# Split the first recurrent-input weight load and its derived sums into halves, so the first products start earlier

A Trainium2 kernel in raw Bass, reviewed for correctness before it was run.

## The reference

~~~python
import math
import jax, jax.numpy as jnp
from jax import lax
import numpy as np
D_MODEL = 1024
BATCH = 1
SEQ = 256
DEPTH = 1
D_RNN = 1024
RNN_BLOCKS = 16
RNN_BLOCK = D_RNN // RNN_BLOCKS
CONV_W = 4
RGLRU_C = 8.0
N_HEADS = 8
HEAD_DIM = 64
V_DIM = 2 * HEAD_DIM
ATT_QK = N_HEADS * 2 * HEAD_DIM
ATT_V = N_HEADS * V_DIM
Q_BLOCK = 128
N_BRANCH = 2
D_IN = 2 * D_RNN + 2 * ATT_QK + ATT_V + N_BRANCH * D_MODEL
NUM_BUCKETS = 32
MAX_EXACT = NUM_BUCKETS // 2
MAX_DISTANCE = 128
N_EXPERTS = 32
TOP_K = 4
D_FF = D_MODEL
SWIGLU_LIMIT = 7.0
SWIGLU_ALPHA = 1.702
MOE_BLOCK = 128
EPS = 1e-6
NEG_INF = -1e30
kernel_name = 'hybrid_rglru_diffattn_moe_block'
def rms_norm(x, g):
    xf = x.astype(jnp.float32)
    y = xf * lax.rsqrt(jnp.mean(xf * xf, axis=-1, keepdims=True) + EPS)
    return (y * g.astype(jnp.float32)).astype(x.dtype)
def lambda_init(layer):
    return 0.8 - 0.6 * math.exp(-0.3 * layer)
def rel_bucket(q_pos, k_pos):
    n = jnp.maximum(q_pos[:, None] - k_pos[None, :], 0)
    nf = jnp.maximum(n, MAX_EXACT).astype(jnp.float32)
    large = MAX_EXACT + (jnp.log(nf / MAX_EXACT) / math.log(MAX_DISTANCE / MAX_EXACT) * (NUM_BUCKETS - MAX_EXACT)).astype(jnp.int32)
    large = jnp.minimum(large, NUM_BUCKETS - 1)
    return jnp.where(n < MAX_EXACT, n, large)
def _lru_combine(c1, c2):
    a1, b1 = c1
    a2, b2 = c2
    return a1 * a2, a2 * b1 + b2
def rglru_branch(xr, gate, conv_w, conv_b, w_a, b_a, w_x, b_x, lru_lambda):
    B, S, _ = xr.shape
    xc = lax.conv_general_dilated(xr, conv_w[:, None, :].astype(xr.dtype), window_strides=(1,), padding=[(CONV_W - 1, 0)], dimension_numbers=('NWC', 'WIO', 'NWC'), feature_group_count=D_RNN) + conv_b
    xb = xc.reshape(B, S, RNN_BLOCKS, RNN_BLOCK)
    r = jax.nn.sigmoid(jnp.einsum('bsnc,ncd->bsnd', xb, w_a) + b_a).reshape(B, S, D_RNN)
    i = jax.nn.sigmoid(jnp.einsum('bsnc,ncd->bsnd', xb, w_x) + b_x).reshape(B, S, D_RNN)
    log_a = -RGLRU_C * r.astype(jnp.float32) * jax.nn.softplus(-lru_lambda.astype(jnp.float32))
    a = jnp.exp(log_a)
    mult = jnp.sqrt(-jnp.expm1(2.0 * log_a))
    u = mult * (i * xc).astype(jnp.float32)
    _, h = lax.associative_scan(_lru_combine, (a, u), axis=1)
    return h.astype(xr.dtype) * jax.nn.gelu(gate, approximate=True)
def diff_attention(q, k, v, lam, lam_init, subln_g, rel_table):
    B, S = q.shape[0], q.shape[1]
    qt = q.transpose(3, 0, 2, 1, 4)
    kt = k.transpose(3, 0, 2, 1, 4)
    vt = v.transpose(0, 2, 1, 3)
    k_pos = jnp.arange(S, dtype=jnp.int32)
    scale = HEAD_DIM ** -0.5
    def block(blk):
        start = blk * Q_BLOCK
        qb = lax.dynamic_slice_in_dim(qt, start, Q_BLOCK, axis=3)
        q_pos = start + jnp.arange(Q_BLOCK, dtype=jnp.int32)
        bias = rel_table[rel_bucket(q_pos, k_pos)].transpose(2, 0, 1).astype(jnp.float32)
        mask = k_pos[None, :] <= q_pos[:, None]
        s = jnp.einsum('nbhqd,nbhkd->nbhqk', qb, kt).astype(jnp.float32) * scale + bias
        p = jax.nn.softmax(jnp.where(mask, s, NEG_INF), axis=-1)
        w = p[0] - lam * p[1]
        return jnp.einsum('bhqk,bhkd->bhqd', w.astype(v.dtype), vt)
    o = lax.map(block, jnp.arange(S // Q_BLOCK, dtype=jnp.int32))
    o = o.transpose(1, 0, 3, 2, 4).reshape(B, S, N_HEADS, V_DIM)
    o = rms_norm(o, subln_g) * (1.0 - lam_init)
    return o.reshape(B, S, ATT_V)
def moe_ffn(h, w_router, b_router, w_gate_e, b_gate_e, w_up_e, b_up_e, w_down_e, b_down_e):
    B, S, D = h.shape
    T = B * S
    TK = T * TOP_K
    xt = h.reshape(T, D)
    logits = (xt @ w_router + b_router).astype(jnp.float32)
    top_val, top_idx = lax.top_k(logits, TOP_K)
    weights = jax.nn.softmax(top_val, axis=-1)
    flat_e = top_idx.reshape(-1)
    flat_tok = jnp.arange(TK, dtype=jnp.int32) // TOP_K
    flat_w = weights.reshape(-1)
    order = jnp.argsort(flat_e)
    s_e, s_tok, s_w = flat_e[order], flat_tok[order], flat_w[order]
    counts = jnp.bincount(flat_e, length=N_EXPERTS)
    starts = jnp.cumsum(counts) - counts
    padded = (counts + MOE_BLOCK - 1) // MOE_BLOCK * MOE_BLOCK
    ends_p = jnp.cumsum(padded)
    starts_p = ends_p - padded
    dest = starts_p[s_e] + (jnp.arange(TK, dtype=jnp.int32) - starts[s_e])
    n_blocks = TK // MOE_BLOCK + N_EXPERTS
    P = n_blocks * MOE_BLOCK
    slot_tok = jnp.full((P,), T, dtype=jnp.int32).at[dest].set(s_tok)
    slot_w = jnp.zeros((P,), jnp.float32).at[dest].set(s_w)
    block_expert = jnp.minimum(jnp.searchsorted(ends_p, jnp.arange(n_blocks, dtype=jnp.int32) * MOE_BLOCK, side='right'), N_EXPERTS - 1)
    x_slots = xt.at[slot_tok].get(mode='fill', fill_value=0).reshape(n_blocks, MOE_BLOCK, D)
    def expert_block(args):
        xb, e = args
        g = xb @ w_gate_e[e] + b_gate_e[e]
        u = xb @ w_up_e[e] + b_up_e[e]
        g = jnp.minimum(g, SWIGLU_LIMIT)
        u = jnp.clip(u, -SWIGLU_LIMIT, SWIGLU_LIMIT)
        act = (u + 1.0) * (g * jax.nn.sigmoid(SWIGLU_ALPHA * g))
        return act @ w_down_e[e] + b_down_e[e]
    y_slots = lax.map(expert_block, (x_slots, block_expert)).reshape(P, D)
    y = jnp.zeros((T, D), h.dtype).at[slot_tok].add(slot_w[:, None].astype(h.dtype) * y_slots, mode='drop')
    return y.reshape(B, S, D)
def setup_inputs(seed: int = 0) -> dict:
    key = jax.random.key(seed)
    ks = jax.random.split(key, 32)
    L = DEPTH
    def nrm(k, shape, scale):
        return jax.random.normal(k, shape, jnp.float32) * scale
    a0 = jax.random.uniform(ks[9], (L, D_RNN), jnp.float32, 0.9, 0.999)
    return {
        'x': nrm(ks[0], (BATCH, SEQ, D_MODEL), 1.0),
        'norm_mix_g': 1.0 + nrm(ks[1], (L, D_MODEL), 0.05),
        'w_in': nrm(ks[2], (L, D_MODEL, D_IN), D_MODEL ** -0.5),
        'conv_w': nrm(ks[3], (L, CONV_W, D_RNN), CONV_W ** -0.5),
        'conv_b': nrm(ks[4], (L, D_RNN), 0.02),
        'w_rg_a': nrm(ks[5], (L, RNN_BLOCKS, RNN_BLOCK, RNN_BLOCK), RNN_BLOCK ** -0.5),
        'b_rg_a': nrm(ks[6], (L, RNN_BLOCKS, RNN_BLOCK), 0.02),
        'w_rg_x': nrm(ks[7], (L, RNN_BLOCKS, RNN_BLOCK, RNN_BLOCK), RNN_BLOCK ** -0.5),
        'b_rg_x': nrm(ks[8], (L, RNN_BLOCKS, RNN_BLOCK), 0.02),
        'lru_lambda': jnp.log(a0) - jnp.log1p(-a0),
        'diff_lambda_q1': nrm(ks[10], (L, HEAD_DIM), 0.1),
        'diff_lambda_k1': nrm(ks[11], (L, HEAD_DIM), 0.1),
        'diff_lambda_q2': nrm(ks[12], (L, HEAD_DIM), 0.1),
        'diff_lambda_k2': nrm(ks[13], (L, HEAD_DIM), 0.1),
        'subln_g': 1.0 + nrm(ks[14], (L, V_DIM), 0.05),
        'rel_bias_table': nrm(ks[15], (NUM_BUCKETS, N_HEADS), 0.3),
        'w_proj_rnn': nrm(ks[16], (L, D_RNN, D_MODEL), D_RNN ** -0.5),
        'w_proj_att': nrm(ks[17], (L, ATT_V, D_MODEL), ATT_V ** -0.5),
        'w_out': nrm(ks[18], (L, D_MODEL, D_MODEL), D_MODEL ** -0.5),
        'norm_ffn_g': 1.0 + nrm(ks[19], (L, D_MODEL), 0.05),
        'w_router': nrm(ks[20], (L, D_MODEL, N_EXPERTS), D_MODEL ** -0.5),
        'b_router': nrm(ks[21], (L, N_EXPERTS), 0.01),
        'w_gate_e': nrm(ks[22], (L, N_EXPERTS, D_MODEL, D_FF), D_MODEL ** -0.5),
        'b_gate_e': nrm(ks[23], (L, N_EXPERTS, D_FF), 0.02),
        'w_up_e': nrm(ks[24], (L, N_EXPERTS, D_MODEL, D_FF), D_MODEL ** -0.5),
        'b_up_e': nrm(ks[25], (L, N_EXPERTS, D_FF), 0.02),
        'w_down_e': nrm(ks[26], (L, N_EXPERTS, D_FF, D_MODEL), D_FF ** -0.5),
        'b_down_e': nrm(ks[27], (L, N_EXPERTS, D_MODEL), 0.02),
        'norm_final_g': 1.0 + nrm(ks[28], (D_MODEL,), 0.05),
    }
def reference(x, norm_mix_g, w_in, conv_w, conv_b, w_rg_a, b_rg_a, w_rg_x, b_rg_x, lru_lambda, diff_lambda_q1, diff_lambda_k1, diff_lambda_q2, diff_lambda_k2, subln_g, rel_bias_table, w_proj_rnn, w_proj_att, w_out, norm_ffn_g, w_router, b_router, w_gate_e, b_gate_e, w_up_e, b_up_e, w_down_e, b_down_e, norm_final_g):
    B, S, D = x.shape
    o0 = 0
    o1 = o0 + D_RNN
    o2 = o1 + D_RNN
    o3 = o2 + ATT_QK
    o4 = o3 + ATT_QK
    o5 = o4 + ATT_V
    for l in range(DEPTH):
        h = rms_norm(x, norm_mix_g[l])
        proj = h @ w_in[l]
        xr, gr = proj[..., o0:o1], proj[..., o1:o2]
        q = proj[..., o2:o3].reshape(B, S, N_HEADS, 2, HEAD_DIM)
        k = proj[..., o3:o4].reshape(B, S, N_HEADS, 2, HEAD_DIM)
        v = proj[..., o4:o5].reshape(B, S, N_HEADS, V_DIM)
        gates = jax.nn.sigmoid(proj[..., o5:].reshape(B, S, N_BRANCH, D_MODEL))
        y_rnn = rglru_branch(xr, gr, conv_w[l], conv_b[l], w_rg_a[l], b_rg_a[l], w_rg_x[l], b_rg_x[l], lru_lambda[l])
        lam_init = lambda_init(l)
        lam = (jnp.exp(jnp.sum(diff_lambda_q1[l].astype(jnp.float32) * diff_lambda_k1[l].astype(jnp.float32)))
               - jnp.exp(jnp.sum(diff_lambda_q2[l].astype(jnp.float32) * diff_lambda_k2[l].astype(jnp.float32))) + lam_init)
        y_att = diff_attention(q, k, v, lam, lam_init, subln_g[l], rel_bias_table)
        merged = gates[..., 0, :] * (y_rnn @ w_proj_rnn[l]) + gates[..., 1, :] * (y_att @ w_proj_att[l])
        x = x + merged @ w_out[l]
        hf = rms_norm(x, norm_ffn_g[l])
        x = x + moe_ffn(hf, w_router[l], b_router[l], w_gate_e[l], b_gate_e[l], w_up_e[l], b_up_e[l], w_down_e[l], b_down_e[l])
    return rms_norm(x, norm_final_g)
_drawn_inputs = setup_inputs
def setup_inputs(seed=0):
    import zlib
    import numpy as np
    out = dict(_drawn_inputs(seed))
    spreads = {}
    factors = {'b_rg_a': 20.541,
     'b_rg_x': 14.037,
     'diff_lambda_q1': 4.374,
     'b_gate_e': 6.717,
     'b_up_e': 8.0,
     'b_down_e': 6.354,
     'b_router': 2.73}
    for name, (base, spread) in spreads.items():
        noise = np.random.default_rng([zlib.crc32(name.encode()), seed]).standard_normal(out[name].shape)
        drawn = base * np.exp(spread * noise) if base else spread * noise
        out[name] = __import__('jax').numpy.asarray(drawn.astype(out[name].dtype))
    for name, factor in factors.items():
        out[name] = (out[name] * factor).astype(out[name].dtype)
    return out
~~~

## The kernel before

This version passed the check below.

Parts that the change does not touch are left out, as marked.

~~~python
import math
from contextlib import ExitStack
import numpy as np
import concourse.bass as bass
from concourse import mybir
F32 = mybir.dt.float32
BF16 = mybir.dt.bfloat16
I32 = mybir.dt.int32
ALU = mybir.AluOpType
ACT = mybir.ActivationFunctionType
AX_X = mybir.AxisListType.X
P = 128
D = 1024
KC = D // P
T = 256
TT = T // P
H = 8
HD = 64
VD = 128
RB = 64
NBUCKET = 32
NE = 32
TOPK = 4
JB = 64
JOBS = 48
MORE = JOBS - NE
AHEAD = 5
BODY = 2
RING = 5
HALVES = 2
WARM = 11
CH = 512
HALF = CH // 2
NQ = 2
HEAD_ROWS = 32
GATE_BANKS = [0, 2, 3, 4, 5, 6, 7, 1]
KQ = KC // NQ
DIFFS = 384
EPS = 1e-6
NEG = -1e30
LIMIT = 7.0
SWIGLU_ALPHA = 1.702
RGLRU_C = 8.0
LAM_INIT = 0.8 - 0.6 * math.exp(-0.3 * 0)
GELU_A = 0.044715
GELU_B = math.sqrt(2.0 / math.pi)
V_CONVW, V_CONVB, V_BA, V_BX, V_LAM, V_SUB, V_FFN = 0, 32, 40, 48, 56, 64, 65
NV = 73
COLUMN = {"xr": 0, "gr": D, "q": 2 * D, "k": 3 * D, "v": 4 * D, "g0": 5 * D, "g1": 6 * D}
BLOCKED = ["k", "gr", "g0", "g1", "prnn", "patt"]
STREAM = [(m, c) for m in ["xr", "v", "q"] for c in range(D // CH)]
XR_ORDER = (0, 2, 4, 1, 3, 6, 5)
CONV_ORDER = (2, 3, 0, 1)
UNITS = [("xr", 0, n) for n in XR_ORDER]
UNITS += [(m, c, b) for m, c in STREAM[2:] for b in range(4 if m == "v" else 2)]
UNITS += [(m, 0, n) for m in BLOCKED for n in range(7)]
SUMS_OF_XR, PARTS_OF_XR = 5, 6
SUMS_OF_VALUE, PARTS_OF_VALUE = SUMS_OF_XR + 4, PARTS_OF_XR + 7
PIECES = [(0, 0, CH), (0, CH, CH), (1, 0, CH), (1, CH, CH // 2), (1, CH + CH // 2, CH // 2)]
def unit(name, n=0):
    return [i for i, (m, _, _) in enumerate(UNITS) if m == name][n]
def xr_done(n):
    return XR_ORDER.index(n) + 1
def block_done(j, n):
    return unit(BLOCKED[j], n) + 1
def block_out(j, n):
    return unit("k") + (2 * j + n if j < 4 else 4 + j + n)
def block_sums(j, n):
    return SUMS_OF_VALUE + 4 * j + n
# ... lines 70 to 74 left out
    for m in range(DIFFS):
        n = T - 1 - m
        if n < 0:
            b = NBUCKET
        elif n < half:
            b = n
        else:
            b = min(half + int(math.log(n / half) / math.log(128 / half) * half), NBUCKET - 1)
        out[b, m] = 1.0
    return out
SIGNALS = """gain_then_block_21_loaded rows_turned rows_ready x_0_then_block_11_loaded x_1_then_block_12_loaded first_then_block_22_loaded vectors_loaded
gate_inputs_loaded conv_swapped_mid conv_swapped_high bias_tables_loaded
lambda_vectors_loaded bias_tile_loaded last_steps_loaded first_steps_loaded steps_ahead_loaded late_tables_loaded
final_norm_loaded
fourth_then_early_quarter_loaded first_quarters_used  x_again_loaded residual_copied out_stored
warm_tile_ready identity_ready constants_ready bias_rows_cleared bias_row_terms triangle_ready job_tiles_cleared
token_sums_ready x_squared x_ms x_std x_normed norm_turned norm_low_ready norm_high_ready
sums_ready parts_ready bias_vector_done lambda_sums_ready lambda_exps_ready softplus_in
softplus_exp softplus_ready conv_ready gates_done gates_out decay_ready multiplier_in
multiplier_ready scan_ready gelu_square gelu_in tanh_ready rnn_ready
scores_done scores_ready exps_done weights_ready weights_turned weights_out head_done head_out
heads_squared heads_summed heads_scaled heads_std att_ready merged mixed
unit_done unit_out prnn_gated out_loaded_0 out_loaded_1 out_done router_scaled
mixed_squared mixed_ms mixed_std ffn_turned ffn_low_out ffn_high_out
logits_done top_ready route_exps mask_ready slots_done slot_columns_ready early_selection counts_done overflow_ready ends_done
# ... lines 100 to 102 left out
JOB_SIGNALS = """selection gathered_low gathered_high input_low input_high expert_onehot gate_done gate_clamped
sigmoid gate_ready up_done up_clamped activation activation_turned activation_out weighted_selection
scatter_turned scatter_ready half_used down_done output_half_out output_out last_high_out scattered""".split()
def hybrid_block(nc, A, out):
    with ExitStack() as ctx:
        def sb(name, shape, dt=F32):
            return ctx.enter_context(nc.sbuf_tensor(name, shape, dt))
        def sem(name):
            return ctx.enter_context(nc.semaphore(name))
        WG = sb("w_gate_sb", [P, KC, D])
        WU = sb("w_up_sb", [P, KC, D])
        WD = sb("w_down_sb", [P, KC, D])
# ... lines 115 to 199 left out
        edge = [ctx.enter_context(nc.psum_tensor(f"bank{i}", [P, 512], F32)) for i in (0, 1)]
        both = [ctx.enter_context(nc.psum_tensor(f"banks{i}", [P, 2, 512], F32)) for i in (2, 4)]
        last = [ctx.enter_context(nc.psum_tensor(f"bank{i}", [P, 512], F32)) for i in (6, 7)]
# ... lines 203 to 205 left out
        def quarters(ps):
            return ps[:, :].rearrange("p (a b) -> p a b", a=4)
        def by_step(src):
            return src.rearrange("s (c p) -> s c p", c=KC)
        def columns_of(src):
            return src.rearrange("s (p c) -> s c p", c=KC)
        slot_place = [bank[5][:, 0:NE], bank[4][:, 0:NE]]
# ... lines 213 to 222 left out
        WQ = [WG[:, 2 * n:2 * n + 2, :].rearrange("p a n -> p (a n)").rearrange("p (k n) -> p k n", k=KQ) for n in range(4)]
        DQ = [wst[:, n // 2, n % 2 * KQ:(n % 2 + 1) * KQ, :] for n in range(4)]
        UQ = WU[:, 2:4, :].rearrange("p a n -> p (a n)").rearrange("p (k n) -> p k n", k=KQ)
        EQ, OQ, VQ = tile(8, KQ), tile(0, KQ), tile(10, KQ)
# ... lines 227 to 243 left out
        scratch = nc.dram_tensor("bias_scratch", (H, DIFFS), F32, kind="Internal").ap()
# ... lines 245 to 251 left out
        x_loaded = [s["x_0_then_block_11_loaded"], s["x_1_then_block_12_loaded"]]
        xr_loaded = [s["first_then_block_22_loaded"], chunk_loaded[0], chunk_loaded[1], s["fourth_then_early_quarter_loaded"]]
        block_loaded = x_loaded + [s["gain_then_block_21_loaded"], s["first_then_block_22_loaded"]]
        last_pieces = [last_down_loaded[1] + quarter_loaded[0], quarter_loaded[1] + half_loaded[4]]
        ODD_SLOT = {1: 1, 3: 3, 5: 4}
# ... lines 257 to 261 left out
        def pair_turn(it, i, x):
            m = 6 * i + x
            if m % 2:
                return it * (16 * BODY) + 16 * (m // 6 + 1)
            return it * (16 * 6 * BODY // 4) + 16 * (m // 4 + 1)
        def broadcast(a, shape):
            return bass.AP(a.tensor, a.offset, [[0, P], [1, shape]])
        block = ctx.enter_context(nc.Block())
        @block.sync
        def _(eng):
            eng.dma_start(hn[:, 0, :], A["x"][0, 0:P, :]).then_inc(x_loaded[0], 16)
            eng.dma_start(gain[:, :], A["norm_mix_g"].rearrange("l (c p) -> (l c) p", p=P)).then_inc(s["gain_then_block_21_loaded"], 16)
            for b in (0, 2, 1, 3):
                rows, col = b // 2 * CH, COLUMN["xr"] + b % 2 * CH
                eng.dma_start(xr_blocks[b], A["w_in"][0][rows:rows + CH, col:col + CH].rearrange("(k p) n -> p k n", p=P)
                              ).then_inc(xr_loaded[b], 16)
                if b == 0:
                    eng.dma_start(hn[:, 1, :], A["x"][0, P:T, :]).then_inc(x_loaded[1], 16)
            def chunk(i):
                m, c = STREAM[i]
                w, col = A["w_in"][0], COLUMN[m] + c * CH
                src = w[:, col:col + CH].rearrange("(k p) n -> p k n", p=P)
                place = value_low if m == "v" else wst[:, c]
                eng.dma_start(place, src).then_inc(chunk_loaded[i % 2], 16)
            for r, a in ((V_CONVB, A["conv_b"]), (V_LAM, A["lru_lambda"])):
                eng.dma_start(pv[r:r + KC, :], a.rearrange("l (c p) -> (l c) p", p=P)).then_inc(s["vectors_loaded"], 16)
            eng.dma_start(pv[V_CONVW:V_CONVW + 4 * KC, :], A["conv_w"].rearrange("l w (c p) -> (l w c) p", p=P)
                          ).then_inc(s["vectors_loaded"], 16)
            for r, a in ((V_BA, A["b_rg_a"]), (V_BX, A["b_rg_x"])):
                eng.dma_start(pv[r:r + KC, :], a.rearrange("l (c b) d -> (l c) (b d)", b=2)
                              ).then_inc(s["vectors_loaded"], 16)
            eng.dma_start(pv[V_SUB:V_SUB + 1, :], A["subln_g"]).then_inc(s["vectors_loaded"], 16)
            eng.dma_start(pv[V_FFN:V_FFN + KC, :], A["norm_ffn_g"].rearrange("l (c p) -> (l c) p", p=P)
                          ).then_inc(s["vectors_loaded"], 16)
            eng.dma_start(rel[0:NBUCKET, :], A["rel_bias_table"]).then_inc(s["bias_tables_loaded"], 16)
            eng.dma_start(onehot, A["bucket_onehot"]).then_inc(s["bias_tables_loaded"], 16)
            eng.wait_ge(chunk_loaded[0], 16)
            chunk(2)
            eng.wait_ge(chunk_loaded[1], 16)
            eng.dma_start(value_high, A["w_in"][0][:, COLUMN["v"] + CH:COLUMN["v"] + D].rearrange("(k p) n -> p k n", p=P)
                          ).then_inc(chunk_loaded[1], 16)
            for n, name in enumerate(["diff_lambda_q1", "diff_lambda_k1", "diff_lambda_q2", "diff_lambda_k2"]):
                eng.dma_start(lamv[:, n, :], broadcast(A[name], HD)).then_inc(s["lambda_vectors_loaded"], 16)
            for g, name in enumerate(["w_rg_a", "w_rg_x"]):
                for half in range(2):
                    src = A[name][0].rearrange("(n b) c d -> b c n d", b=2)[half]
                    rows = half ^ g
                    eng.dma_start(gate_blocks[rows * RB:(rows + 1) * RB, g * KC:(g + 1) * KC, :],
                                  src).then_inc(s["gate_inputs_loaded"], 16)
            eng.dma_start(wr[:, :, :], A["w_router"][0].rearrange("(k p) e -> p k e", p=P)
                          ).then_inc(s["late_tables_loaded"], 16)
            eng.dma_start(brb[:, :], broadcast(A["b_router"], NE)).then_inc(s["late_tables_loaded"], 16)
            eng.dma_start(g2T[:, :], A["norm_ffn_g"].rearrange("l (p c) -> (l p) c", c=KC)
                          ).then_inc(s["late_tables_loaded"], 16)
            eng.wait_ge(s["rows_ready"], 3)
            eng.dma_start(scratch[:, :], bias_vec).then_inc(s["bias_tile_loaded"], 16)
            eng.wait_ge(s["bias_tile_loaded"], 16)
            shifted = bass.AP(scratch.tensor, scratch.offset, [[1, P], [DIFFS, H], [1, T]])
            eng.dma_start(tb[:, :, :], shifted).then_inc(s["bias_tile_loaded"], 16)
            def whole_load(m, slot, expert):
                src = A[m][0][expert, :, :].rearrange("a (p k) n -> p (a k) n", p=P)
                eng.dma_start(ring[slot][:, :, :], src).then_inc(half_loaded[slot][0], 16)
                eng.sem_inc(half_loaded[slot][1], 16)
            def expert_load(m, slot, q, expert):
                if m == "w_down_e":
                    rows = D // NQ
                    src = A[m][0][expert, q * rows:(q + 1) * rows, :].rearrange("a (p k) n -> p (a k) n", p=P)
                else:
                    src = A[m][0][expert, :, :].rearrange("a (p k) n -> p (a k) n", p=P)[:, q * KQ:(q + 1) * KQ, :]
                eng.dma_start(ring[slot][:, q * KQ:(q + 1) * KQ, :], src).then_inc(half_loaded[slot][q], 16)
            def quarter_load(m, slot, first, expert, done):
                if m == "w_down_e":
                    q = first // KQ
                    src = A[m][0][expert, q * CH:(q + 1) * CH, :].rearrange("a (p k) n -> p (a k) n", p=P)
                    src = src[:, first % KQ:first % KQ + 2, :]
                else:
                    src = A[m][0][expert, :, :].rearrange("a (p k) n -> p (a k) n", p=P)[:, first:first + 2, :]
                eng.dma_start(ring[slot][:, first:first + 2, :], src).then_inc(done, 16)
            def out_chunk(c):
                eng.dma_start(out_weights[c], A["w_out"][0][:, c * CH:(c + 1) * CH].rearrange("(k p) n -> p k n", p=P)
# ... lines 342 to 351 left out
            def steps(m, slot, first, last, expert, done):
                if m == "w_down_e":
                    q = first // KQ
                    src = A[m][0][expert, q * CH:(q + 1) * CH, :].rearrange("(p k) n -> p k n", p=P)
                    src = src[:, first % KQ:last - q * KQ, :]
                else:
                    src = A[m][0][expert, :, :].rearrange("(p k) n -> p k n", p=P)[:, first:last, :]
                eng.dma_start(ring[slot][:, first:last, :], src).then_inc(done, 16)
            def apart(x, m, expert, done):
                k, place = step_apart[x]
                src = A[m][0][expert, :, :].rearrange("(p k) n -> p k n", p=P)
                eng.dma_start(place, src[:, k, :]).then_inc(done, 16)
            def block_load(j, b):
                m = BLOCKED[j]
                w = A[{"prnn": "w_proj_rnn", "patt": "w_proj_att"}[m] if j >= 4 else "w_in"][0]
                rows, col = b // 2 * CH, (COLUMN[m] if j < 4 else 0) + b % 2 * CH
                eng.wait_ge(block_loaded[b], 16 * (j + 1))
                eng.dma_start(blocks_at[j][b], w[rows:rows + CH, col:col + CH].rearrange("(k p) n -> p k n", p=P)
                              ).then_inc(block_loaded[b], 16)
            eng.wait_ge(s["conv_ready"], 3)
# ... lines 372 to 374 left out
            eng.wait_ge(s["unit_done"], unit("v", 7) + 1)
            block_load(0, 0)
            block_load(0, 1)
            chunk(5)
            block_load(0, 2)
            block_load(1, 1)
            eng.wait_ge(s["unit_done"], unit("q", 1) + 1)
            block_load(0, 3)
            eng.wait_ge(s["bias_rows_cleared"], 1)
            for copy in range(3):
                rows = slice(copy * NE, (copy + 1) * NE)
                for m, name in enumerate(["b_gate_e", "b_up_e", "b_down_e"]):
                    eng.dma_start(brow[rows, m, :], A[name][0]).then_inc(s["late_tables_loaded"], 16)
            eng.wait_ge(s["unit_done"], unit("q", 3) + 1)
            block_load(1, 3)
            block_load(1, 2)
            eng.wait_ge(s["unit_done"], block_done(0, 0))
            eng.wait_ge(s["sums_ready"], block_sums(0, 3))
            block_load(1, 0)
            eng.wait_ge(s["unit_done"], block_done(0, 4))
            block_load(2, 2)
            eng.wait_ge(s["unit_done"], block_done(0, 5))
            block_load(2, 1)
            eng.wait_ge(s["unit_done"], block_done(0, 6))
            block_load(2, 3)
# ... lines 400 to 417 left out
            eng.wait_ge(s["scores_ready"], H)
            apart(3, "w_up_e", 1, s["first_steps_loaded"])
            eng.wait_ge(s["unit_done"], block_done(3, 2))
            block_load(4, 3)
# ... lines 422 to 424 left out
            steps("w_gate_e", 0, KQ, KC - 1, 0, half_loaded[0][1])
            steps("w_down_e", 0, KC - 1, KC, 0, s["steps_ahead_loaded"])
            eng.wait_ge(s["head_done"], H)
            block_load(5, 1)
# ... lines 429 to 471 left out
            MATRICES = ["w_gate_e", "w_up_e", "w_gate_e", "w_up_e", "w_down_e", "w_down_e"]
# ... lines 473 to 519 left out
            for q in range(NQ):
                place_free(more, AHEAD, 4, q)
                rows = A["w_down_e"][0][first, q * CH:(q + 1) * CH, :].rearrange("a (p k) n -> p (a k) n", p=P)
                for two, loaded in enumerate((last_down_loaded[0][q], half_loaded[pair_slot(AHEAD, 4)][q])):
                    eng.dma_start(ring[pair_slot(AHEAD, 4)][:, q * KQ + 2 * two:q * KQ + 2 * two + 2, :],
                                  rows[:, 2 * two:2 * two + 2, :]).then_inc(loaded, 16)
            place_free(more, AHEAD, 5, 1)
            for h in range(2):
                for q in range(NQ):
                    rows = A["w_down_e"][0][second, q * CH:(q + 1) * CH, h * CH:(h + 1) * CH].rearrange("a (p k) n -> p (a k) n", p=P)
                    for two in range(2):
                        k = q * KQ + 2 * two
                        eng.dma_start(ring[pair_slot(AHEAD, 5)][:, k:k + 2, h * CH:(h + 1) * CH],
                                      rows[:, 2 * two:2 * two + 2, :]).then_inc(last_pieces[h][k // 2], 16)
            eng.wait_ge(job["half_used"], more * (12 * BODY) + (12 * AHEAD + 3))
            eng.dma_start(gfrow, broadcast(A["norm_final_g"], D)).then_inc(s["final_norm_loaded"], 16)
            eng.wait_ge(s["fin_high"], 1)
            eng.dma_start(out[0, 0:P, CH:D], result[:, 0, CH:D]).then_inc(s["out_stored"], 16)
# ... lines 538 to 544 left out
        def _(eng):
# ... lines 546 to 558 left out
                     allow_small_or_imprecise_dtypes=True).then_inc(s["constants_ready"], 1)
            eng.wait_ge(s["constants_ready"], 4)
            eng.iota(ecol[:, :], [[1, 1]], base=0, channel_multiplier=1,
                     allow_small_or_imprecise_dtypes=True).then_inc(s["constants_ready"], 1)
            eng.wait_ge(s["unit_done"], unit("v", 7) + 1)
            eng.memset(brow, 0.0).then_inc(s["bias_rows_cleared"], 1)
            eng.wait_ge(s["bias_rows_cleared"], 1)
            eng.wait_ge(s["decay_ready"], 2 * KC)
            eng.memset(ohj, 0.0).then_inc(s["job_tiles_cleared"], 1)
            eng.wait_ge(s["job_tiles_cleared"], 1)
            eng.wait_ge(s["weights_ready"], H)
            eng.wait_ge(s["att_ready"], 8)
            eng.wait_ge(s["late_tables_loaded"], 16 * 12)
            eng.tensor_copy(bpart, brow).then_inc(s["bias_row_terms"], 1)
            below, third = slice(0, 2 * NE), slice(0, NE)
            for m in range(3):
                done = 1 + 4 * m
                eng.wait_ge(s["bias_row_terms"], done)
                eng.tensor_tensor(brest[below], brow[below, m, :], bpart[below, m, :], ALU.subtract
                                  ).then_inc(s["bias_row_terms"], 1)
                eng.wait_ge(s["bias_row_terms"], done + 1)
                eng.tensor_copy(bpart[below, m, :], brest[below]).then_inc(s["bias_row_terms"], 1)
                eng.wait_ge(s["bias_row_terms"], done + 2)
                eng.tensor_tensor(brest[third], brest[third], bpart[third, m, :], ALU.subtract
                                  ).then_inc(s["bias_row_terms"], 1)
                eng.wait_ge(s["bias_row_terms"], done + 3)
# ... lines 585 to 596 left out
        def _(eng):
# ... lines 598 to 673 left out
            unit_out(unit("q"))
            eng.wait_ge(s["bias_tile_loaded"], 32)
            for c in range(KC):
                eng.activation(yrT[:, c, :], rT[:, c, :], ACT.Tanh, scale=sp[:, 5, c:c + 1]
# ... lines 678 to 820 left out
        def _(eng):
# ... lines 822 to 842 left out
                    eng.tensor_copy(gainT[:, :], bank[7][:, 0:KC]).then_inc(s["rows_ready"], 1)
                    eng.wait_ge(s["rows_ready"], 1)
                    norm_high(0)
            first, second = hT[:, :, 0:P], hT[:, :, P:T]
            xr_11, xr_12, xr_21, xr_22 = xr_blocks
            norm_high(1)
            eng.wait_ge(xr_loaded[0], 16)
            eng.wait_ge(xr_loaded[1], 16)
            eng.tensor_tensor(xr_12[:, 0:2], xr_12[:, 0:2], xr_11[:, 0:2], ALU.subtract).then_inc(s["sums_ready"], 1)
            eng.wait_ge(s["norm_low_ready"], KC)
            eng.wait_ge(s["norm_high_ready"], KC)
            eng.tensor_tensor(token_sums[0], second[:, 0:KQ], second[:, KQ:KC], ALU.add).then_inc(s["token_sums_ready"], 1)
            eng.tensor_tensor(xr_12[:, 2:KQ], xr_12[:, 2:KQ], xr_11[:, 2:KQ], ALU.subtract).then_inc(s["sums_ready"], 1)
            eng.wait_ge(s["token_sums_ready"], 1)
            eng.tensor_tensor(token_sums[1], token_sums[0], first[:, 0:KQ], ALU.subtract).then_inc(s["token_sums_ready"], 1)
            eng.wait_ge(xr_loaded[3], 16)
            eng.wait_ge(s["sums_ready"], 2)
            eng.tensor_tensor(xr_two, xr_22, xr_12, ALU.subtract).then_inc(s["sums_ready"], 1)
            eng.tensor_tensor(token_sums[2], first[:, 0:KQ], second[:, 0:KQ], ALU.subtract).then_inc(s["token_sums_ready"], 1)
            eng.wait_ge(s["unit_done"], xr_done(0))
            eng.wait_ge(s["sums_ready"], 3)
            eng.tensor_tensor(xr_11, xr_two, xr_11, ALU.subtract).then_inc(s["sums_ready"], 1)
            eng.tensor_tensor(token_sums[3], first[:, KQ:KC], token_sums[1], ALU.subtract).then_inc(s["token_sums_ready"], 1)
            eng.wait_ge(s["unit_done"], xr_done(2))
            eng.tensor_tensor(xr_21, xr_21, xr_two, ALU.subtract).then_inc(s["sums_ready"], 1)
            _, xr_q12, xr_q21, xr_q22 = xr_quarters
            def xr_part(n, out, part, done):
                eng.wait_ge(s["unit_done"], xr_done(n))
                if done:
                    eng.wait_ge(s["parts_ready"], done)
                eng.tensor_tensor(out, part, quarters(xr_bank[n]), ALU.add).then_inc(s["parts_ready"], 1)
            eng.wait_ge(s["unit_out"], 1)
            xr_part(1, xr_q12, xr_q21, 0)
# ... lines 876 to 889 left out
            eng.wait_ge(chunk_loaded[1], 32)
            eng.tensor_tensor(weight_sums[0], high[:, 0:KQ], low[:, 0:KQ], ALU.subtract).then_inc(s["sums_ready"], 1)
            xr_part(6, xr_q12, xr_q12, 4)
            for n in range(4):
                if n == 1:
                    xr_part(5, xr_q21, xr_q21, 5)
                if n == 2:
                    eng.wait_ge(s["sums_ready"], SUMS_OF_XR + 1)
                    eng.tensor_tensor(weight_sums[1], high[:, KQ:KC], weight_sums[0], ALU.subtract).then_inc(s["sums_ready"], 1)
                    eng.wait_ge(s["unit_out"], 7)
                if n == 3:
                    eng.wait_ge(s["unit_done"], xr_done(6))
                    eng.wait_ge(s["sums_ready"], SUMS_OF_XR + 2)
                    eng.tensor_tensor(weight_sums[3], low[:, KQ:KC], weight_sums[1], ALU.subtract).then_inc(s["sums_ready"], 1)
                eng.wait_ge(s["parts_ready"], 5 if n < 2 else 6)
                for c in (2 * CONV_ORDER[n], 2 * CONV_ORDER[n] + 1):
# ... lines 906 to 915 left out
                ins.then_inc(s["conv_ready"], 1)
            eng.tensor_tensor(weight_sums[2], high[:, KQ:KC], high[:, 0:KQ], ALU.subtract).then_inc(s["sums_ready"], 1)
            eng.wait_ge(s["conv_ready"], 4)
            eng.wait_ge(s["unit_out"], unit("v") + 1)
# ... lines 920 to 923 left out
            eng.wait_ge(s["unit_out"], unit("v", 1) + 1)
            eng.wait_ge(s["parts_ready"], PARTS_OF_XR + 2)
            eng.tensor_tensor(part_sum, part_two_sum, part_five, ALU.add).then_inc(s["parts_ready"], 1)
            eng.wait_ge(s["parts_ready"], PARTS_OF_XR + 3)
            eng.tensor_tensor(vS[:, 0, CH:D], part_sum, bank[4][:, :], ALU.add).then_inc(s["parts_ready"], 1)
            eng.wait_ge(s["parts_ready"], PARTS_OF_XR + 4)
            eng.wait_ge(s["unit_done"], unit("v", 7) + 1)
            eng.tensor_tensor(part_sum, part_two_sum, bank[1][:, :], ALU.add).then_inc(s["parts_ready"], 1)
            eng.wait_ge(s["parts_ready"], PARTS_OF_XR + 5)
            eng.tensor_tensor(vS[:, 1, 0:CH], part_sum, bank[7][:, :], ALU.add).then_inc(s["parts_ready"], 1)
            eng.tensor_tensor(vS[:, 1, CH:D], part_sum, part_five, ALU.add).then_inc(s["parts_ready"], 1)
# ... lines 935 to 948 left out
            eng.tensor_scalar(sp[:, 5, :], sp[:, 7, :], RGLRU_C, None, ALU.mult).then_inc(s["softplus_ready"], 1)
            eng.wait_ge(s["lambda_vectors_loaded"], 64)
            for n in range(2):
                link(eng.tensor_tensor(lamv[:, 2 * n, :], lamv[:, 2 * n, :], lamv[:, 2 * n + 1, :], ALU.mult))
# ... lines 953 to 1064 left out
            def scores_in(h):
# ... lines 1066 to 1069 left out
                if h == 0:
                    eng.wait_ge(s["bias_tile_loaded"], 32)
                link(eng.tensor_tensor(s1, both[b][:, :, 0:T], tb[:, h:h + 1, :].to_broadcast([P, 2, T]), ALU.add))
                link(eng.tensor_tensor(s0, both[b][:, :, T:T + P], tb[:, h:h + 1, P:T].to_broadcast([P, 2, P]), ALU.add))
# ... lines 1074 to 1138 left out
                                         ).then_inc(s["att_ready"], 1)
            block_part(4, 5)
            token_sum(5, 0)
            token_sum(5, 1)
            block_sum(5, 3)
            token_sum(5, 2)
            block_part(4, 6)
            token_sum(5, 3)
            eng.wait_ge(s["unit_out"], block_out(3, 2))
            eng.wait_ge(s["tanh_ready"], 3)
            for n in range(1, 7):
                block_part(5, n)
            eng.wait_ge(s["late_tables_loaded"], 16 * 12)
            eng.tensor_tensor(wr[:, :, :], wr[:, :, :],
                              pvT[:, V_FFN:V_FFN + KC].rearrange("p (k a) -> p k a", a=1).to_broadcast([P, KC, NE]),
                              ALU.mult).then_inc(s["router_scaled"], 1)
            eng.wait_ge(s["job_tiles_cleared"], 1)
            for copy in range(3):
                rows = slice(copy * NE, (copy + 1) * NE)
                ins = eng.tensor_copy(ohj[rows, 0:NE], ident[rows, rows])
            link(ins)
            def expert_onehot(b, n):
                eng.tensor_scalar(ohb[b], ones[:, 0:JB], ohj[:, n], None, ALU.mult).then_inc(job["expert_onehot"], 1)
            eng.wait_ge(s["merged"], 4)
            expert_onehot(0, slice(0, 1))
# ... lines 1164 to 1179 left out
            def top(t):
# ... lines 1181 to 1183 left out
                link(eng.scalar_tensor_tensor(out=r_log[:, t, :], in0=bank[1][:, t * NE:(t + 1) * NE],
                                              scalar=small[:, t, 4:5], in1=brb[:, :], op0=ALU.mult, op1=ALU.add))
                link(eng.max(r_max[:, t, :], r_log[:, t, :]))
            def choose(t):
# ... lines 1188 to 1360 left out
        def _(eng):
# ... lines 1362 to 1369 left out
            warm(2)
            def turn(src, t, ready, turned):
                for half in range(2):
                    eng.wait_ge(ready[half], t + 1)
                    for c in range(4):
                        f = 4 * half + c
                        ins = eng.transpose(bank[2 + 2 * t + half][:, c * P:(c + 1) * P], src[:, t, f * P:(f + 1) * P],
                                            ident[:, :])
                    ins.then_inc(turned, 1)
            def xr_product(n):
                ps = xr_bank[n]
                xr_11, xr_12, xr_21, xr_22 = xr_blocks
                if n in (0, 2, 6):
                    eng.wait_ge(xr_loaded[{0: 0, 2: 2, 6: 3}[n]], 16)
                if n == 2:
                    eng.wait_ge(s["unit_out"], 1)
                    eng.wait_ge(s["norm_high_ready"], KC // 2)
                if n in (4, 1, 3, 6):
                    eng.wait_ge(s["token_sums_ready"], {4: 1, 1: 2, 3: 3, 6: 4}[n])
                if n in (4, 1, 3, 5):
                    eng.wait_ge(s["sums_ready"], {4: 1, 1: 3, 3: 4, 5: 5}[n])
                if n == 6:
                    eng.wait_ge(s["parts_ready"], 2)
                if n == 5:
                    eng.wait_ge(s["unit_out"], 7)
                tokens, w = ((hT[:, 0:KQ, 0:P], xr_11), (token_sums[1], xr_two), (hT[:, KQ:KC, 0:P], xr_21),
                             (token_sums[2], xr_11), (token_sums[0], xr_12), (hT[:, KQ:KC, P:T], xr_21),
                             (token_sums[3], xr_22))[n]
                for i in range(KQ * KQ):
                    f, k = (i % KQ, i // KQ) if n in (0, 4) else (i // KQ, i % KQ)
                    if n == 4 and (f, k) == (0, 2):
                        eng.wait_ge(s["sums_ready"], 2)
                    if n == 0 and f == 0:
                        eng.wait_ge(s["norm_low_ready"], k + 1)
                    ins = eng.matmul(ps[:, f * P:(f + 1) * P], w[:, k, f * P:(f + 1) * P], tokens[:, k, :],
                                     start=(n not in (2, 6) and i == 0), stop=(k == KQ - 1), skip_group_check=True)
                ins.then_inc(s["unit_done"], 1)
            turn(hn, 0, [s["x_normed"]] * 2, s["norm_turned"])
            xr_product(0)
            turn(hn, 1, [s["x_normed"]] * 2, s["norm_turned"])
            for n in (2, 4, 1):
                xr_product(n)
            def product(u, rhs=None, lhsT=None, ready=None):
                m, c, b = UNITS[u]
# ... lines 1414 to 1419 left out
                if rhs is not None:
                    for n in range(2):
                        for k in range(KC):
                            if ready is not None and n == 0:
                                eng.wait_ge(*ready(k))
                            ins = eng.matmul(ps[:, n * T:(n + 1) * T], w[:, k, (2 * b + n) * P:(2 * b + n + 1) * P],
# ... lines 1426 to 1451 left out
            value_product(token_sums[3], high[:, KQ:KC], bank[4])
            eng.wait_ge(s["sums_ready"], SUMS_OF_XR + 1)
            eng.wait_ge(s["parts_ready"], 4)
            value_product(token_sums[0], weight_sums[0], bank[5])
            eng.wait_ge(s["sums_ready"], SUMS_OF_XR + 2)
            value_product(token_sums[1], weight_sums[1], bank[6])
            eng.wait_ge(s["sums_ready"], SUMS_OF_XR + 3)
            value_product(second[:, KQ:KC], weight_sums[3], bank[7])
            eng.wait_ge(s["sums_ready"], SUMS_OF_XR + 4)
            eng.wait_ge(s["parts_ready"], 5)
            value_product(token_sums[2], weight_sums[2], bank[1], 2)
            eng.wait_ge(s["gate_inputs_loaded"], 96)
            eng.wait_ge(s["unit_out"], unit("v", 7) + 1)
            eng.wait_ge(s["parts_ready"], PARTS_OF_XR + 4)
            for n in range(KC // 2):
                eng.wait_ge(s["conv_ready"], n + 1)
                if n >= 2:
                    eng.wait_ge(s["conv_swapped_high" if n == 3 else "conv_swapped_mid"], 32)
                if n == 3:
                    eng.wait_ge(s["parts_ready"], PARTS_OF_XR + 6)
                for b in range(2):
                    c = 2 * CONV_ORDER[n] + b
# ... lines 1474 to 1485 left out
            def block_product(j, n):
# ... lines 1487 to 1507 left out
                if j >= 4:
                    eng.wait_ge(s["rnn_ready" if j == 4 else "att_ready"], j - 3 if j == 4 and n in (0, 2, 5) else 4 if n in (0, 2, 5)
                                else (1 if j == 4 else 4) + {1: 2, 3: 3, 4: 1, 6: 4}[n])
                if n in (0, 2):
# ... lines 1512 to 1633 left out
            def add_residual(t, h):
                eng.matmul(columns_of(bank[4 + 2 * t + h][:, :]), ident[:, :], by_step(x2p[:, t, :])[:, :, h * JB:(h + 1) * JB],
                           start=False, stop=True, skip_group_check=True)
            def every_fourth(src, c):
                return src.rearrange("s (p c) -> s c p", c=KQ)[:, c, :]
            def gather(q, ps, t):
# ... lines 1640 to 1691 left out
            def contraction(it, i, x, b, ps, q, between={}):
# ... lines 1693 to 1698 left out
                if (i, x) in ((0, 6), (0, 7), (1, 3)):
                    eng.wait_ge(s["steps_ahead_loaded"], 16 * 4)
                for k in range(q * KQ, (q + 1) * KQ):
                    for work in between.get(k, ()):
                        work(ins)
                    step = w[:, k, :]
                    if i == 0 and x in step_apart and step_apart[x][0] == k:
                        eng.wait_ge(s["last_steps_loaded" if k else "first_steps_loaded"], 32)
                        step = step_apart[x][1]
                    ins = pair(ps, xgT[:, k, b * JB:(b + 1) * JB], step, start=(k == 0), stop=False)
                ins.then_inc(job["half_used"], 1)
            def down(it, i, x, b, ps, q):
                w = ring[pair_slot(i, x)]
                if (i, x) == (0, 4):
                    eng.wait_ge(quarter_loaded[0][q], 16)
                    eng.wait_ge(s["steps_ahead_loaded"], 16 * 4)
                eng.wait_ge(half_loaded[pair_slot(i, x)][q], pair_turn(it, i, x))
                for k in range(q * KQ, (q + 1) * KQ):
# ... lines 1717 to 1888 left out
_INS = ["x", "norm_mix_g", "w_in", "conv_w", "conv_b", "w_rg_a", "b_rg_a", "w_rg_x", "b_rg_x", "lru_lambda",
# ... lines 1890 to 1892 left out
def kernel(**inputs):
# ... lines 1894 to 1897 left out
    for name in _INS:
        a = np.ascontiguousarray(inputs[name])
        arrays[f"in_{name}"] = a
        args[name] = nc.dram_tensor(f"in_{name}", a.shape, mybir.dt.from_np(a.dtype), kind="ExternalInput").ap()
    arrays["in_bucket_onehot"] = bucket_onehot()
    args["bucket_onehot"] = nc.dram_tensor("in_bucket_onehot", (NBUCKET + 1, DIFFS), F32, kind="ExternalInput").ap()
    result = nc.dram_tensor("out_0", (1, T, D), F32, kind="ExternalOutput").ap()
# ... lines 1905 to 1908 left out
~~~

## The change

The first weight block of the recurrent projection is loaded in two halves, so that the first product can begin once two of its four contraction steps have landed. The second half signals a semaphore that later counts the late tables, so no extra semaphore is needed. The combined sum `xr_two` is also formed in two halves, and the product that uses it runs contraction-step outermost, so it can start on the first half while the second is computed. All counts and waits on the shared semaphores are moved to match.

~~~diff
--- before.py
+++ after.py
@@ -53,9 +53,9 @@
 CONV_ORDER = (2, 3, 0, 1)
 UNITS = [("xr", 0, n) for n in XR_ORDER]
 UNITS += [(m, c, b) for m, c in STREAM[2:] for b in range(4 if m == "v" else 2)]
 UNITS += [(m, 0, n) for m in BLOCKED for n in range(7)]
-SUMS_OF_XR, PARTS_OF_XR = 5, 6
+SUMS_OF_XR, PARTS_OF_XR = 6, 6
 SUMS_OF_VALUE, PARTS_OF_VALUE = SUMS_OF_XR + 4, PARTS_OF_XR + 7
 PIECES = [(0, 0, CH), (0, CH, CH), (1, 0, CH), (1, CH, CH // 2), (1, CH + CH // 2, CH // 2)]
 def unit(name, n=0):
     return [i for i, (m, _, _) in enumerate(UNITS) if m == name][n]
@@ -83,9 +83,9 @@
         out[b, m] = 1.0
     return out
 SIGNALS = """gain_then_block_21_loaded rows_turned rows_ready x_0_then_block_11_loaded x_1_then_block_12_loaded first_then_block_22_loaded vectors_loaded
 gate_inputs_loaded conv_swapped_mid conv_swapped_high bias_tables_loaded
-lambda_vectors_loaded bias_tile_loaded last_steps_loaded first_steps_loaded steps_ahead_loaded late_tables_loaded
+lambda_vectors_loaded bias_tile_loaded last_steps_loaded first_steps_loaded steps_ahead_loaded low_half_then_late_tables_loaded
 final_norm_loaded
 fourth_then_early_quarter_loaded first_quarters_used  x_again_loaded residual_copied out_stored
 warm_tile_ready identity_ready constants_ready bias_rows_cleared bias_row_terms triangle_ready job_tiles_cleared
 token_sums_ready x_squared x_ms x_std x_normed norm_turned norm_low_ready norm_high_ready
@@ -272,12 +272,15 @@
             eng.dma_start(hn[:, 0, :], A["x"][0, 0:P, :]).then_inc(x_loaded[0], 16)
             eng.dma_start(gain[:, :], A["norm_mix_g"].rearrange("l (c p) -> (l c) p", p=P)).then_inc(s["gain_then_block_21_loaded"], 16)
             for b in (0, 2, 1, 3):
                 rows, col = b // 2 * CH, COLUMN["xr"] + b % 2 * CH
-                eng.dma_start(xr_blocks[b], A["w_in"][0][rows:rows + CH, col:col + CH].rearrange("(k p) n -> p k n", p=P)
-                              ).then_inc(xr_loaded[b], 16)
+                src = A["w_in"][0][rows:rows + CH, col:col + CH].rearrange("(k p) n -> p k n", p=P)
                 if b == 0:
+                    eng.dma_start(xr_blocks[0][:, 0:2], src[:, 0:2]).then_inc(xr_loaded[0], 16)
                     eng.dma_start(hn[:, 1, :], A["x"][0, P:T, :]).then_inc(x_loaded[1], 16)
+                    eng.dma_start(xr_blocks[0][:, 2:KQ], src[:, 2:KQ]).then_inc(s["low_half_then_late_tables_loaded"], 16)
+                else:
+                    eng.dma_start(xr_blocks[b], src).then_inc(xr_loaded[b], 16)
             def chunk(i):
                 m, c = STREAM[i]
                 w, col = A["w_in"][0], COLUMN[m] + c * CH
                 src = w[:, col:col + CH].rearrange("(k p) n -> p k n", p=P)
@@ -299,8 +302,9 @@
             chunk(2)
             eng.wait_ge(chunk_loaded[1], 16)
             eng.dma_start(value_high, A["w_in"][0][:, COLUMN["v"] + CH:COLUMN["v"] + D].rearrange("(k p) n -> p k n", p=P)
                           ).then_inc(chunk_loaded[1], 16)
+            eng.wait_ge(s["low_half_then_late_tables_loaded"], 16)
             for n, name in enumerate(["diff_lambda_q1", "diff_lambda_k1", "diff_lambda_q2", "diff_lambda_k2"]):
                 eng.dma_start(lamv[:, n, :], broadcast(A[name], HD)).then_inc(s["lambda_vectors_loaded"], 16)
             for g, name in enumerate(["w_rg_a", "w_rg_x"]):
                 for half in range(2):
@@ -308,12 +312,12 @@
                     rows = half ^ g
                     eng.dma_start(gate_blocks[rows * RB:(rows + 1) * RB, g * KC:(g + 1) * KC, :],
                                   src).then_inc(s["gate_inputs_loaded"], 16)
             eng.dma_start(wr[:, :, :], A["w_router"][0].rearrange("(k p) e -> p k e", p=P)
-                          ).then_inc(s["late_tables_loaded"], 16)
-            eng.dma_start(brb[:, :], broadcast(A["b_router"], NE)).then_inc(s["late_tables_loaded"], 16)
+                          ).then_inc(s["low_half_then_late_tables_loaded"], 16)
+            eng.dma_start(brb[:, :], broadcast(A["b_router"], NE)).then_inc(s["low_half_then_late_tables_loaded"], 16)
             eng.dma_start(g2T[:, :], A["norm_ffn_g"].rearrange("l (p c) -> (l p) c", c=KC)
-                          ).then_inc(s["late_tables_loaded"], 16)
+                          ).then_inc(s["low_half_then_late_tables_loaded"], 16)
             eng.wait_ge(s["rows_ready"], 3)
             eng.dma_start(scratch[:, :], bias_vec).then_inc(s["bias_tile_loaded"], 16)
             eng.wait_ge(s["bias_tile_loaded"], 16)
             shifted = bass.AP(scratch.tensor, scratch.offset, [[1, P], [DIFFS, H], [1, T]])
@@ -383,9 +387,9 @@
             eng.wait_ge(s["bias_rows_cleared"], 1)
             for copy in range(3):
                 rows = slice(copy * NE, (copy + 1) * NE)
                 for m, name in enumerate(["b_gate_e", "b_up_e", "b_down_e"]):
-                    eng.dma_start(brow[rows, m, :], A[name][0]).then_inc(s["late_tables_loaded"], 16)
+                    eng.dma_start(brow[rows, m, :], A[name][0]).then_inc(s["low_half_then_late_tables_loaded"], 16)
             eng.wait_ge(s["unit_done"], unit("q", 3) + 1)
             block_load(1, 3)
             block_load(1, 2)
             eng.wait_ge(s["unit_done"], block_done(0, 0))
@@ -567,9 +571,9 @@
             eng.memset(ohj, 0.0).then_inc(s["job_tiles_cleared"], 1)
             eng.wait_ge(s["job_tiles_cleared"], 1)
             eng.wait_ge(s["weights_ready"], H)
             eng.wait_ge(s["att_ready"], 8)
-            eng.wait_ge(s["late_tables_loaded"], 16 * 12)
+            eng.wait_ge(s["low_half_then_late_tables_loaded"], 16 * 13)
             eng.tensor_copy(bpart, brow).then_inc(s["bias_row_terms"], 1)
             below, third = slice(0, 2 * NE), slice(0, NE)
             for m in range(3):
                 done = 1 + 4 * m
@@ -851,17 +855,20 @@
             eng.tensor_tensor(xr_12[:, 0:2], xr_12[:, 0:2], xr_11[:, 0:2], ALU.subtract).then_inc(s["sums_ready"], 1)
             eng.wait_ge(s["norm_low_ready"], KC)
             eng.wait_ge(s["norm_high_ready"], KC)
             eng.tensor_tensor(token_sums[0], second[:, 0:KQ], second[:, KQ:KC], ALU.add).then_inc(s["token_sums_ready"], 1)
+            eng.wait_ge(s["low_half_then_late_tables_loaded"], 16)
             eng.tensor_tensor(xr_12[:, 2:KQ], xr_12[:, 2:KQ], xr_11[:, 2:KQ], ALU.subtract).then_inc(s["sums_ready"], 1)
             eng.wait_ge(s["token_sums_ready"], 1)
             eng.tensor_tensor(token_sums[1], token_sums[0], first[:, 0:KQ], ALU.subtract).then_inc(s["token_sums_ready"], 1)
             eng.wait_ge(xr_loaded[3], 16)
             eng.wait_ge(s["sums_ready"], 2)
-            eng.tensor_tensor(xr_two, xr_22, xr_12, ALU.subtract).then_inc(s["sums_ready"], 1)
+            for k in (0, 2):
+                eng.tensor_tensor(xr_two[:, k:k + 2], xr_22[:, k:k + 2], xr_12[:, k:k + 2], ALU.subtract
+                                  ).then_inc(s["sums_ready"], 1)
             eng.tensor_tensor(token_sums[2], first[:, 0:KQ], second[:, 0:KQ], ALU.subtract).then_inc(s["token_sums_ready"], 1)
             eng.wait_ge(s["unit_done"], xr_done(0))
-            eng.wait_ge(s["sums_ready"], 3)
+            eng.wait_ge(s["sums_ready"], 4)
             eng.tensor_tensor(xr_11, xr_two, xr_11, ALU.subtract).then_inc(s["sums_ready"], 1)
             eng.tensor_tensor(token_sums[3], first[:, KQ:KC], token_sums[1], ALU.subtract).then_inc(s["token_sums_ready"], 1)
             eng.wait_ge(s["unit_done"], xr_done(2))
             eng.tensor_tensor(xr_21, xr_21, xr_two, ALU.subtract).then_inc(s["sums_ready"], 1)
@@ -1147,9 +1154,9 @@
             eng.wait_ge(s["unit_out"], block_out(3, 2))
             eng.wait_ge(s["tanh_ready"], 3)
             for n in range(1, 7):
                 block_part(5, n)
-            eng.wait_ge(s["late_tables_loaded"], 16 * 12)
+            eng.wait_ge(s["low_half_then_late_tables_loaded"], 16 * 13)
             eng.tensor_tensor(wr[:, :, :], wr[:, :, :],
                               pvT[:, V_FFN:V_FFN + KC].rearrange("p (k a) -> p k a", a=1).to_broadcast([P, KC, NE]),
                               ALU.mult).then_inc(s["router_scaled"], 1)
             eng.wait_ge(s["job_tiles_cleared"], 1)
@@ -1386,20 +1393,22 @@
                     eng.wait_ge(s["norm_high_ready"], KC // 2)
                 if n in (4, 1, 3, 6):
                     eng.wait_ge(s["token_sums_ready"], {4: 1, 1: 2, 3: 3, 6: 4}[n])
                 if n in (4, 1, 3, 5):
-                    eng.wait_ge(s["sums_ready"], {4: 1, 1: 3, 3: 4, 5: 5}[n])
+                    eng.wait_ge(s["sums_ready"], {4: 1, 1: 3, 3: 5, 5: 6}[n])
                 if n == 6:
                     eng.wait_ge(s["parts_ready"], 2)
                 if n == 5:
                     eng.wait_ge(s["unit_out"], 7)
                 tokens, w = ((hT[:, 0:KQ, 0:P], xr_11), (token_sums[1], xr_two), (hT[:, KQ:KC, 0:P], xr_21),
                              (token_sums[2], xr_11), (token_sums[0], xr_12), (hT[:, KQ:KC, P:T], xr_21),
                              (token_sums[3], xr_22))[n]
                 for i in range(KQ * KQ):
-                    f, k = (i % KQ, i // KQ) if n in (0, 4) else (i // KQ, i % KQ)
-                    if n == 4 and (f, k) == (0, 2):
-                        eng.wait_ge(s["sums_ready"], 2)
+                    f, k = (i % KQ, i // KQ) if n in (0, 1, 4) else (i // KQ, i % KQ)
+                    if n == 0 and (f, k) == (0, 2):
+                        eng.wait_ge(s["low_half_then_late_tables_loaded"], 16)
+                    if n in (1, 4) and (f, k) == (0, 2):
+                        eng.wait_ge(s["sums_ready"], 2 if n == 4 else 4)
                     if n == 0 and f == 0:
                         eng.wait_ge(s["norm_low_ready"], k + 1)
                     ins = eng.matmul(ps[:, f * P:(f + 1) * P], w[:, k, f * P:(f + 1) * P], tokens[:, k, :],
                                      start=(n not in (2, 6) and i == 0), stop=(k == KQ - 1), skip_group_check=True)
~~~

## The check

The check is the build for the chip, then a run in the instruction-level simulator with its race detector on. The run must end, and the outputs must be finite and agree with the reference within bounds. The ways it can end:

A. it passes
B. a data race: two accesses to the same memory (SBUF, PSUM or DRAM) that nothing orders, a PSUM bank conflict among them
C. a semaphore race: a wait that different increments can meet, or an increment or clear that is not ordered with a wait and can change what the wait sees
D. deadlock or hang: instructions wait on each other for ever, whether the build finds the cycle, the simulator stops, or the run times out
E. NaN or inf turns up in an output or on the way
F. wrong values: finite, but they differ from the reference by more than the check allows
G. a read of memory that was never written or still holds another tile's data, or an access out of bounds
H. the build refuses the kernel: no space, an operand or instruction that the hardware rules do not allow, or a check of the builder such as low-precision accumulation
I. the chip stops the program with an error

## The review, before the run

**The shared DMA semaphore (highest risk).** `low_half_then_late_tables_loaded` first receives 16 from the second half of block 0. It then receives 16 each from `wr`, `brb`, `g2T` and the nine `brow` loads.
- The total is 1 + 3 + 9 = 13 transfers, and both final waits now read `16 * 13`.
- A wait for 16 would be ambiguous if a table load could fill the count. The sync engine executes `eng.wait_ge(s["low_half_then_late_tables_loaded"], 16)` before issuing `wr`, so only the low half can bring the count to 16.
- The waits for 16 on the vector and tensor engines are therefore unambiguous. No wait names a value between 16 and 208.
- `chunk_loaded[0]` already follows this scheme: it serves `xr_loaded[1]`, and sync waits for 16 before `chunk(2)`.

**`first_then_block_22_loaded`.** It still gets exactly one increment of 16 at the start, now from `src[:, 0:2]`. The `16 * (j + 1)` arithmetic in `block_load` for block 3 is unchanged. This signal now covers only steps 0 and 1, so every reader of `xr_11` needs checking:
- The vector subtraction on `[:, 0:2]` waits for `xr_loaded[0]` and reads only that half.
- The subtraction on `[:, 2:KQ]` now follows the wait for 16 on the low half.
- Product 0 runs k outermost and waits at `(f, k) == (0, 2)`, before its first read of step 2.
- The in-place `xr_11 = xr_two - xr_11` follows `xr_done(0)` and both earlier vector reads. Product 3 waits for that result.

**`sums_ready`.** The vector order is `xr_12` low 1, `xr_12` high 2, `xr_two` low 3, `xr_two` high 4, `xr_11` 5, `xr_21` 6.
- `SUMS_OF_XR` is 6, and `SUMS_OF_VALUE` and `block_sums` derive from it.
- Product 4 waits for 1, then 2. Product 1 waits for 3, then 4. Product 3 waits for 5 and product 5 for 6. All match.
- The vector wait before reading the whole of `xr_two` is now 4. It also precedes the `xr_21` update, which additionally waits for `xr_done(2)`.
- The two `xr_two` instructions write disjoint steps. Their inputs are covered by `xr_loaded[3]` and by `sums_ready` at 2.

**Overlap inside a tile.** Product 1 may read `xr_two` steps 0 and 1 while the vector engine writes steps 2 and 3. The regions are disjoint, and the wait for 4 precedes the read of step 2. Product 4 already used this arrangement with `xr_12`. The low-half DMA likewise touches none of the bytes that product 0 reads first.

**PSUM.** In product 1 only the order of (f, k) changes.
- `start` is still set at `i == 0`, which is (0, 0) in both orders. It clears the written bits of the bank once.
- The first matmul on each of the other three column groups overwrites, and later steps accumulate. The Trainium skill's PSUM page describes this rule for groups on disjoint columns.
- Products 0 and 4 already ran in this order. The k order within each column group is unchanged, so the sums are the same.

**Progress.** The new sync wait depends only on a DMA that sync has already issued, and the new vector and tensor waits depend on that same DMA. Vector needs product 0, which needs the low half and the norms. Product 1 needs `sums_ready` at 4, which needs no later product. There is no cycle.

**Shapes.** `xr_blocks[0][:, 0:2]` and `src[:, 0:2]` are both [128, 2, 512], and the other halves match likewise. The local name `src` is reassigned before each later use.

**Least trust.** The omitted lines deserve the least trust. A leftover `late_tables_loaded` there would fail the build, and a literal `sums_ready` count there would be one short. The visible omitted-code users go through `SUMS_OF_XR` and `block_sums`, and both visible waits on the renamed signal were updated.

A 92%, B 2%, C 2%, D 1%, E 0.5%, F 1%, G 0.5%, H 1%, I 0%.

Forecast: A.

## The result

The version passed the check. It also gave the right result on a Trainium2 chip.

## Which parts matter

Each of these was run through the same check:

- the change without its part at lines 276 to 303 (from `eng.dma_start(xr_blocks[b], A["w_in"][0][rows:rows + CH, col:col + CH]`) of the kernel before: failed with a semaphore race ("SemaphoreRace: PE (I-2429) waits for semaphore $116 low_half_then_late_tables_loaded >= 16, which can be met by SP (I-80) (incremented it to 16) and also by SP (I-82) (incremented it to 48): on hardware the wait may pass after either.")

## Why

**The shared DMA semaphore.** `low_half_then_late_tables_loaded` receives 13 transfers of 16: the second half of block 0, `wr`, `brb`, `g2T`, and nine `brow` loads. PE and the vector engine wait for 16, meaning the low half. The vector engine and GpSimd wait for `16 * 13`, meaning everything.

A wait for 16 is safe only if no table load can supply that 16. Sync ensures this with `eng.wait_ge(s["low_half_then_late_tables_loaded"], 16)`, placed before the DMA of `wr`. The count must have reached 16 through the half block before any table load is issued. Later increments can only be seen after the half has landed.

The run with a part left out shows the danger. Without lines 276 to 303 the half load and the sync wait are both missing. PE's wait can then be met "by SP (I-80) (incremented it to 16) and also by SP (I-82) (incremented it to 48)". Those values fit `wr` and `g2T`, the first and third of three loads issued one after another with no wait between them. The run removed load and wait together, so it does not isolate the wait. A version that keeps the half load but drops only the sync wait was not run. In the printed code, the sync waits left before `wr` name other transfers.

**The final count.** Leaving `16 * 12` in place would have counted only 12 of the 13 transfers (not run).

**Readers of `xr_11`.** `xr_loaded[0]` now covers steps 0 and 1 only. Product 0 waits for it through `eng.wait_ge(xr_loaded[{0: 0, 2: 2, 6: 3}[n]], 16)`. It runs with k outermost and waits for the low half at `(f, k) == (0, 2)`, before its first read of step 2. The vector subtraction on `[:, 2:KQ]` follows its own wait for 16. The in-place update of `xr_11` comes after `xr_done(0)`. With f outermost in product 0, step 2 would be reached after two matmuls instead of eight, and most of the early start would be lost.

**`sums_ready`.** The increments are `xr_12` halves 1 and 2, `xr_two` halves 3 and 4, `xr_11` 5, `xr_21` 6. Product 4 waits for 1 then 2, product 1 for 3 then 4, product 3 for 5, product 5 for 6. `SUMS_OF_XR` is 6, so the visible later waits shift by one through it and `block_sums`. Had it stayed 5, the wait for `SUMS_OF_XR + 1` would be met by `xr_21` instead of `weight_sums[0]` (not run).

**Product 1's new order.** It now runs k outermost, and the wait for 4 at `(f, k) == (0, 2)` precedes any read of steps 2 and 3 of `xr_two`. Only matmul 0 carries `start`. The Trainium skill's PSUM page says such a matmul clears the written bits of its whole bank on the quadrants it writes. The other three column groups therefore overwrite on their first visit and add afterwards. The k order inside each column is unchanged, so each sum keeps its order. A `start` on every k = 0 matmul would have cleared the bits of the earlier groups, whose next step would then overwrite instead of add (not run).

**Not settled.** The definitions of `xr_two` and `xr_bank` are left out above. The pass covers them, but the text does not show why they hold. No timing is shown, so whether the split starts work earlier is unknown.

## On a chip

The version also gave the right result on a Trainium2 chip, but the number of chip runs is not shown and a run samples only the interleavings that occurred. The Trainium skill's DMA page says that only a transfer's full increment of 16 means its data has landed; the code waits for 16, which is the half block's full count because sync holds back the table loads, and for 208, which is the total of all 13 transfers. Speed is shown by nothing above.

## The review in hindsight

The forecast of A was right. The deciding step was the remark that sync waits for 16 "before issuing `wr`, so only the low half can bring the count to 16". The run without lines 276 to 303 failed at exactly this semaphore, with table loads able to meet PE's wait. That fits the review's choice of it as the highest risk.

The counts also hold: 13 transfers against `16 * 13`, and six increments of `sums_ready` against each product's wait.

There is one small gap. For product 0 the review names the wait before step 2 but not the one that protects steps 0 and 1, which is `eng.wait_ge(xr_loaded[{0: 0, 2: 2, 6: 3}[n]], 16)`. The line is printed above and closes the point.

## What to carry to other kernels

When a DMA semaphore is reused for a second purpose, find the line that keeps the later transfers from being issued until the first has reached its full count. Without such ordering a wait can be met by the wrong transfer, as PE's wait could be in the run with the part left out, where the half load was missing too. When one signalled step is split into two, recount every later threshold on that semaphore, and check that each consumer's loop order reaches the second half only after its own wait. When the loop of a PSUM product that carries `start` is reordered so that its column groups interleave in one bank, check that `start` still falls once, on that product's first matmul into the bank.
